# A change to a kernel

A Trainium2 kernel in raw Bass. Each change is traced through the code before it is run; then its result is given, and at the end why.

## The inputs

From the reference program:

~~~python
D_MODEL = 1024
BATCH = 1
SEQ = 512
DEPTH = 2
HEAD_DIM = 64
GROUP_HEADS = 4
GROUP_WIDTH = GROUP_HEADS * HEAD_DIM
N_MIXERS = 4
MIX_WIDTH = N_MIXERS * GROUP_WIDTH
DIFF_HALF = HEAD_DIM // 2
MLSTM_CHUNK = 64
MLSTM_CONV = 4
HGRN_KEY = 64
HGRN_CHUNK = 16
NSA_KV_DIM = HEAD_DIM
CMP_LEN = 32
CMP_STRIDE = 16
SEL_BLOCK = 64
SEL_TOPK = 16
WINDOW = 512
Q_BLOCK = 128
N_GROUPS = 4
EXPERTS_PER_GROUP = 8
TOPK_IN_GROUP = 2
D_EXPERT = 256
EPS = 1e-6
NEG_INF = -1e30
LB_FLOOR = 1e-30
F32 = jnp.float32
IN_WIDTHS = (
    GROUP_WIDTH, GROUP_WIDTH, GROUP_WIDTH,
    GROUP_WIDTH, GROUP_WIDTH, GROUP_WIDTH, GROUP_HEADS, GROUP_HEADS, GROUP_WIDTH,
    GROUP_HEADS * HGRN_KEY, GROUP_HEADS * HGRN_KEY, GROUP_WIDTH, GROUP_WIDTH,
    GROUP_WIDTH, 6 * NSA_KV_DIM, 3 * GROUP_HEADS,
)
IN_COLS = sum(IN_WIDTHS)
kernel_name = "hymba_style_diffattn_mlstm_hgrn2_nsa_hmoe"
~~~

The reference program's inputs, by name, type and shape:

~~~text
x: float32 [1, 512, 1024]
norm_mix: float32 [2, 1024]
norm_ffn: float32 [2, 1024]
w_in: float32 [2, 1024, 3476]
w_out: float32 [2, 1024, 1024]
diff_q_gain: float32 [2, 32]
diff_k_gain: float32 [2, 32]
diff_lambda: float32 [2, 4, 32]
diff_sub_gain: float32 [2, 4, 64]
mlstm_conv: float32 [2, 4, 512]
mlstm_gate_bias: float32 [2, 2, 4]
mlstm_out_gain: float32 [2, 4, 64]
hgrn_lower_bounds: float32 [2, 256]
hgrn_out_gain: float32 [2, 4, 64]
nsa_cmp_pos: float32 [2, 2, 32, 64]
nsa_cmp_w1: float32 [2, 2, 2048, 64]
nsa_cmp_w2: float32 [2, 2, 64, 64]
nsa_q_gain: float32 [2, 64]
nsa_k_gain: float32 [2, 3, 64]
nsa_out_gain: float32 [2, 4, 64]
moe_w_group: float32 [2, 1024, 4]
moe_b_group: float32 [2, 4]
moe_w_expert: float32 [2, 1024, 32]
moe_b_expert: float32 [2, 32]
moe_w_gate: float32 [2, 4, 8, 1024, 256]
moe_w_up: float32 [2, 4, 8, 1024, 256]
moe_w_down: float32 [2, 4, 8, 256, 1024]
~~~

## The kernel

This version passes the check below. Parts that the changes do not touch are left out, as marked.

~~~python
import math
from contextlib import ExitStack
import numpy as np
import concourse.bass as bass
from concourse import mybir
F32 = mybir.dt.float32
I32 = mybir.dt.int32
ALU = mybir.AluOpType
ACT = mybir.ActivationFunctionType
AX = mybir.AxisListType
LAYERS, SEQ, DIM = 2, 512, 1024
P = 128
NC = SEQ // P
KD = DIM // P
# ... lines 15 to 21 left out
NCMP = (SEQ - CMP_LEN) // CMP_STRIDE + 1
CW32 = NCMP + 1
EXPERTS, GROUPS, PER_GROUP, FF = 32, 4, 8, 256
# ... lines 25 to 30 left out
W_IN = [(2824, 384), (1800, 512), (2312, 512), (768, 512), (1540, 260), (1280, 260), (0, 512), (3208, 268),
# ... lines 32 to 45 left out
Y_AT = (AQ, BV, CI, DQ)
LOADS = len(W_IN) + 2
R_NK, R_BG, R_BE, R_LAM, RW = 0, 192, 196, 228, 356
# ... lines 49 to 55 stand in the diff
for _h in range(HEADS):
    for _c in range(2):
        MAPS.append((("h", 2 * _h + _c), 2 + _h // 2, ALL, AV + HD * _h, _h, _h))
for _h in range(HEADS):
    for _c in range(2):
        MAPS.append((("q", 4 + _h // 2), 6 + _c, slice(HD * (_h % 2), HD * (_h % 2 + 1)), (VS, VW)[_c],
# ... lines 62 to 69 left out
     [(("q", 6), ("gain", 3))], [(("q", 7), ("gain", 4))]]
ST = 1808
SLOTS = 64
# ... lines 73 to 82 stand in the diff
        if k + 1 < PAIRED // 2:
            out += [("S", i) for i in UNITS[k + 1]]
        elif k + 1 < len(UNITS) and (k + 1 - PAIRED // 2) % 2 == 0:
# ... lines 86 to 93 left out
def psum_plan():
    at, used, turn = {}, [0] * 8, {}
    rings = {"tiles": (0, 1, 2), "side": (3, 4, 5, 6, 7), "all": tuple(range(8))}
    def add(ring, key):
        banks = rings[ring]
        b = banks[turn.get(ring, 0) % len(banks)]
        turn[ring] = turn.get(ring, 0) + 1
        at[key] = (b, used[b])
        used[b] += 1
    ends = []
    for l in range(LAYERS):
# ... lines 105 to 132 left out
        for h in range(HEADS):
            for s in range(NC):
                add("side", (l, "ms", h, s))
            add("side", (l, "mo", h))
        for k in range(KD):
            add("all", (l, "qk", k))
        add("all", (l, "cs"))
        for kind, i in attention_order():
# ... lines 141 to 149 stand in the diff
                if b == 1:
                    add("all", (l, "rt"))
        add("all", (l, "rk"))
        add("all", (l, "rb"))
        ends.append(tuple(used))
    return at, ends
class Steps:
    def __init__(self, eng, own):
        self.eng, self.own, self.n = eng, own, {}
    def count(self, ins, sem):
        ins.then_inc(sem, 1)
        self.n[id(sem)] = self.n.get(id(sem), 0) + 1
        return self.n[id(sem)]
    def then(self, ins, sem=None):
        sem = self.own if sem is None else sem
        self.eng.wait_ge(sem, self.count(ins, sem))
def build(nc, d, out):
    ctx = ExitStack()
    with ctx:
        def sb(name, shape, dt=F32):
            return ctx.enter_context(nc.sbuf_tensor(name, shape, dt))
        def sem(name):
            return ctx.enter_context(nc.semaphore(name))
        X = sb("X", [P, NC, DIM])
        K = sb("K", [P, KW_ALL])
        R = sb("R", [P, RW])
        C = sb("C", [P, CW])
        M = sb("area", [P, 44112])
        st = sb("stats", [P, ST])
        def area(a, shape):
            n = int(np.prod(shape))
            v = M[:, a:a + n]
            if len(shape) == 2:
                v = v.rearrange("p (a b) -> p a b", a=shape[0])
            if len(shape) == 3:
                v = v.rearrange("p (a b c) -> p a b c", a=shape[0], b=shape[1])
            return v
        tok = area(0, [NC, DIM])
        hT = area(40016, [KD, SEQ])
        Pn = area(4096, [NC, PW])
        wring = area(13392, [2, KD, 512])
# ... lines 191 to 219 left out
        U = M[:, 2048:4096].rearrange("p (a v i) -> p a v i", a=2, v=HD)
        decay = M[:, 25680:27728].rearrange("p (a v i) -> p a v i", a=2, v=HD)
        ysq = area(0, [NC, GW])
        msq = area(25184, [NC, HD])
        Y = [Pn[:, :, a:a + GW] for a in Y_AT]
        wgu = [area(a, [2, KD, FF]) for a in (0, 6144, 25680)] + [X[:, :, :].rearrange("p c (k f) -> p (c k f)", f=FF)
# ... lines 226 to 233 stand in the diff
        actT = area(12700, [2, P])
        rt = area(12956, [NC, 36])
        wr = area(13100, [KD, 36])
        rtmp = area(37968, [16 * EXPERTS])
        hots = area(38480, [NC, 2 * EXPERTS])
        hots8 = area(38480, [2 * NC, EXPERTS])
        rk = area(38736, [NC + 1, EXPERTS])
        nblk = area(38896, [EXPERTS])
        bend = area(38928, [EXPERTS])
        bst = area(38960, [EXPERTS])
        hg = area(21584, [2, 512])
        hgT = area(22608, [2, 4, P])
        sil = area(23632, [2, 2 * P])[0:SLOTS]
# ... lines 247 to 255 stand in the diff
        index = sb("index", [P, 2, 2], I32)
        psum = [ctx.enter_context(nc.psum_tensor(f"bank{i}", [P, 512], F32)) for i in range(8)]
        at, ends = psum_plan()
        at_st = [0]
        def small(*shape):
            n = int(np.prod(shape))
# ... lines 262 to 270 left out
        ms, rs = small(152), small(152)
# ... lines 272 to 279 left out
        rbest, rsecond, rmark, gprob, rx1 = (small(NC) for _ in range(5))
        ghot, rx0 = small(NC, GROUPS), small(NC, GROUPS)
        hot1, hot2, l8 = (small(NC, PER_GROUP) for _ in range(3))
        rx = (rx0, rx1)
        group_logits = Hv.rearrange("p c (g e) -> p c g e", g=GROUPS)
        rank, blk, quot = (small(2 * NC) for _ in range(3))
        ebf = small(TABW)
        which = small(2 * NC)
        wait = small(TABW)[0:1, :].bitcast(I32)
        oblk8 = small(2 * NC, EXPERTS)
# ... lines 290 to 296 stand in the diff
        s = {n: sem(n) for n in names}
        full = [sem(f"bank_full{i}") for i in range(8)]
        free = [sem(f"bank_free{i}") for i in range(8)]
        x_in = [sem(f"x_in{c}") for c in range(NC)]
        yc_in = [sem(f"yc_in{c}") for c in range(NC)]
        w_in_sem = [sem(f"w_in{i}") for i in range(2)]
        moe = [{n: sem(f"{n}_{l}") for n in """tr_full tr_copied gu_full silu_done act_ready turned_full actT_ready
            y_full y_copied gather0 gather1 scatter0 scatter1 gather_index scatter_index""".split()
                + [f"{n}{i}" for n in ("gu_in", "dn_in") for i in range(RING)]}
               for l in range(LAYERS)]
        h_rows = nc.dram_tensor("h_rows", (2 * SEQ, 512), F32, kind="Internal").ap()
        m_rows = nc.dram_tensor("m_rows", (HEADS, SEQ), F32, kind="Internal").ap()
        x_rows = nc.dram_tensor("x_rows", (SEQ, DIM), F32, kind="Internal").ap()
        y_rows = nc.dram_tensor("y_rows", (4 * SEQ, 512), F32, kind="Internal").ap()
        def take(eng, key):
            b, n = at[key]
            if n:
                eng.wait_ge(free[b], n)
            return psum[b]
        def filled(ins, key):
            ins.then_inc(full[at[key][0]], 1)
        def ready(eng, key):
            b, n = at[key]
            eng.wait_ge(full[b], n + 1)
            return psum[b]
        def release(ins, key):
            ins.then_inc(free[at[key][0]], 1)
        def copied(eng, key):
            b, n = at[key]
            eng.wait_ge(free[b], n + 1)
        def x_ready(eng, l, c=NC - 1):
            if l:
                eng.wait_ge(s["x_new"], NC * (l - 1) + c + 1)
# ... lines 330 to 336 stand in the diff
        def slot(e, u):
            return e % RING if isinstance(e, int) else PEEL % RING + u
        def blocks(eng, more, step):
            for e in range(PEEL):
                step(e, e % 2, e // RING + 1)
            with eng.Fori(0, more) as turn:
# ... lines 343 to 365 left out
        def _(sp):
            for c in range(NC):
                sp.dma_start(X[:, c, :], d["x"][P * c:P * (c + 1), :]).then_inc(x_in[c], 16)
            sp.dma_start(K[:, :], d["constants"]).then_inc(s["const_in"], 16)
            def load_in(l, n):
# ... lines 371 to 382 left out
                sp.dma_start(wring[:, j % 2, :, 0:w], src).then_inc(w_in_sem[j % 2], 16)
            def gate_up(l, e, u, x, emptied):
                m = moe[l]
                if emptied is not None:
                    sp.wait_ge(m["gu_full"], emptied)
                i = slot(e, u)
                for j, name in enumerate(("moe_w_gate", "moe_w_up")):
                    sp.dma_start(wgu[i][:, j],
                                 d[name][l, x].rearrange("e (p k) f -> p (e k) f", p=P)).then_inc(m[f"gu_in{i}"], 16)
            def down(l, e, u, x, emptied):
                m = moe[l]
                if emptied is not None:
                    sp.wait_ge(m["y_full"], emptied)
                i = slot(e, u)
                sp.dma_start(wdn[i][:, :, :], d["moe_w_down"][l, x].rearrange("e (p k) f -> p (e k) f", p=P)) \
                    .then_inc(m[f"dn_in{i}"], 16)
            def fixed(e):
                return slice(e, e + 1)
            def load_first(l):
                for e in range(3):
# ... lines 403 to 422 stand in the diff
                m = moe[l]
                for e in range(RING, PEEL):
                    gate_up(l, e, e % 2, fixed(e), e - RING + 1)
                    if e > RING:
                        down(l, e - 1, (e - 1) % 2, fixed(e - 1), e - RING)
                down(l, PEEL - 1, 1, fixed(PEEL - 1), PEEL - RING)
                more = pairs(sp, l)
                with sp.Fori(0, more) as turn:
                    for u in range(2):
                        e = turn * 2 + (PEEL + u)
                        x = bass.ds(sp.value_load(ebt[0:1, bass.ds(e, 1)], min_val=0, max_val=EXPERTS - 1), 1)
                        emptied = sp.value_load(wait[0:1, bass.ds(e, 1)], min_val=PEEL - RING + 1, max_val=BLOCKS)
# ... lines 435 to 440 left out
                sp.dma_start(X[:, :, :], x_rows.rearrange("(c p) n -> p c n", p=P)).then_inc(s["x_back"], 16)
# ... lines 442 to 449 left out
            for l in range(LAYERS):
                if l:
                    x_ready(sp, l)
                sp.dma_start(R[:, :], d["rows"][l:l + 1, :].to_broadcast([P, RW])).then_inc(s["par_in"], 16)
                sp.dma_start(C[:, :], d["columns"][l]).then_inc(s["par_in"], 16)
                for n in range(LOADS):
                    if l == 0 or n >= 2:
                        load_in(l, n)
                    if n == 1:
                        for i in range(2):
                            sp.dma_start(w1[:, i], d["nsa_cmp_w1"][l, i].rearrange("(j p) m -> p j m", p=P)) \
                                .then_inc(s["w1_in"], 16)
                        for j in range(2):
                            sp.dma_start(w2[HD * j:HD * (j + 1), j, :], d["nsa_cmp_w2"][l, j]).then_inc(s["w1_in"], 16)
                    if n == 7:
                        sp.wait_ge(s["gate_r"], l + 1)
                        sp.dma_start(m_rows, gM[:, :]).then_inc(s["m_out"], 16)
                        sp.wait_ge(s["m_out"], 16 * (l + 1))
                        sp.dma_start(gMb[:, :, :], m_rows.rearrange("(o h) n -> o h n", o=1).to_broadcast([P, HEADS, SEQ])) \
                            .then_inc(s["m_in"], 16)
                    if n == 6:
                        ready(sp, (l, "ho", NC - 1, 1))
                        sp.dma_start(bias[:, :, :], d["alibi"].rearrange("p (n m) -> p n m", n=8)) \
                            .then_inc(s["bias_in"], 16)
                for k in range(KD):
                    ready(sp, (l, "yt", k))
                sp.dma_start(wr[:, :, 0:GROUPS], d["moe_w_group"][l].rearrange("(p k) n -> p k n", p=P)) \
                    .then_inc(s["wr_in"], 16)
                sp.dma_start(wr[:, :, GROUPS:], d["moe_w_expert"][l].rearrange("(p k) n -> p k n", p=P)) \
# ... lines 479 to 487 stand in the diff
                x_ready(sp, LAYERS, c)
                sp.dma_start(out[P * c:P * (c + 1), :], X[:, c, :]).then_inc(s["out_done"], 16)
            sp.wait_ge(s["out_done"], 16 * NC)
        @block.tensor
        def _(pe):
# ... lines 493 to 500 left out
            def loaded(j):
                pe.wait_ge(w_in_sem[j % 2], 16 * (j // 2 + 1))
# ... lines 503 to 518 left out
            def compress_hidden(l):
                pe.wait_ge(s["w1_in"], 64 * (l + 1))
# ... lines 521 to 527 left out
                pe.wait_ge(s["pos_sum"], l + 1)
# ... lines 529 to 671 left out
            def router_rows(l, c):
                for j in range(2):
                    copied(pe, (l, "wo", c, j))
                for i in range(2):
# ... lines 676 to 678 left out
                    filled(last, (l, "h2", c, i))
                if c == 1:
                    take(pe, (l, "rt"))
            def router(l, c):
                t = psum[at[(l, "rt")][0]]
                pe.wait_ge(s["wr_ready"], l + 1)
# ... lines 685 to 692 stand in the diff
                t = take(pe, (l, "rk"))
                pe.wait_ge(s["sel_ready"], l + 1)
                one = K[:, K_IOTA + PER_GROUP - 1:K_IOTA + PER_GROUP].to_broadcast([P, P])
                def counts(c, n):
                    return t[:, EXPERTS * c:EXPERTS * (c + n)]
                pe.matmul(counts(0, 1), K[:, K_UP:K_UP + P], selsum[:, 0, :], start=True, stop=True)
                pe.matmul(counts(1, NC), one, selsum[:, 0, :].rearrange("p (o e) -> p o e", o=1)
                          .to_broadcast([P, NC, EXPERTS]), start=True, stop=False)
                for i in range(1, NC):
                    last = pe.matmul(counts(i + 1, NC - i), one, selsum[:, i, :].rearrange("p (o e) -> p o e", o=1)
                                     .to_broadcast([P, NC - i, EXPERTS]), start=False, stop=False)
                last = pe.matmul(counts(1, NC - 1), K[:, K_UP:K_UP + P], selsum[:, 1:, :].rearrange("p c e -> p (c e)"),
# ... lines 705 to 714 stand in the diff
                m = moe[l]
                more = pairs(pe, l)
                for i in range(8):
# ... lines 718 to 725 left out
                def down(e, u, n):
                    static = isinstance(e, int)
                    pe.wait_ge(m["actT_ready"], e + 1)
                    i = slot(e, u)
                    pe.wait_ge(m[f"dn_in{i}"], n * 16)
                    if not static or e >= 2:
                        pe.wait_ge(m["y_copied"], e - 1)
                    for k in range(2):
                        for j in range(2):
                            last = pe.matmul(psum[6 + u][SLOTS * j:SLOTS * (j + 1), :],
                                             actT[:, u, SLOTS * k:SLOTS * (k + 1)],
                                             wdn[i][:, k, 512 * j:512 * (j + 1)], start=(k == 0), stop=(k == 1),
                                             tile_position=(0, SLOTS * j))
                    last.then_inc(m["y_full"], 1)
                def step(e, u, n):
# ... lines 741 to 758 left out
                    pe.wait_ge(s["const_in"], 16)
# ... lines 760 to 771 left out
            pe.wait_ge(s["const_in"], 16)
            for l in range(LAYERS):
# ... lines 774 to 828 left out
                attend(l)
                for k in YT_ORDER:
                    pe.wait_ge(s["y_ready"], 2 * l + 1 + k // 6)
# ... lines 832 to 847 stand in the diff
                        router(l, c - 2)
                router_rows(l, NC - 1)
                router(l, NC - 2)
# ... lines 851 to 854 left out
        def _(pool):
            last_h_row, last_y_row = pool.to_reg(2 * SEQ - 1), pool.to_reg(4 * SEQ - 1)
            for l in range(LAYERS):
                m = moe[l]
                ready(pool, (l, "rt"))
# ... lines 860 to 866 stand in the diff
                    pool.wait_ge(s["route_ready"], l + 1)
                    pool.wait_ge(m[sig], done)
                    return index[:, i, u:u + 1]
                def gather(e, u):
                    static = isinstance(e, int)
                    pool.wait_ge(s["route_ready"], l + 1)
# ... lines 873 to 879 left out
                def scatter(e, u):
                    static = isinstance(e, int)
                    pool.wait_ge(s["route_ready"], l + 1)
# ... lines 883 to 898 left out
        def _(act):
            sc = Steps(act, s["act_own"])
            def squares(l):
                for c in range(NC):
                    x_ready(act, l, c)
                    act.activation(tok[:, c, :], X[:, c, :], ACT.Square, accum_out=ms[:, c:c + 1]).then_inc(s["ss"], 1)
# ... lines 905 to 920 stand in the diff
            def evens(l, name, col):
                for k in range(0, KD, 2):
                    t = ready(act, (l, name, k))
                    release(act.activation(hT[:, k, :], t[:, :], ACT.Copy, scale=C[:, col + k:col + k + 1]),
                            (l, name, k))
            def qk_tiles(l, k):
                t = ready(act, (l, "qk", k))
                for where, gain in QK_COPIES[k]:
                    ins = act.activation(qk_tile(where), t[:, :], ACT.Copy, scale=gain_column(gain))
                release(ins, (l, "qk", k))
            def copies(l, g, first, end):
                for kind, a, n, what, c in TILES[g][first:end]:
                    key = ptile(l, g, kind, what, c)
                    t = ready(act, key)
                    if kind == "n":
                        ins = act.activation(Pn[:, c, what:what + n], t[:, 0:n], ACT.Copy)
                    elif what[0] == "m":
                        ins = act.activation(mraw[:, int(what[1]), 3:], t[:, :], ACT.Copy)
                    else:
                        ins = act.activation(hqf[:, int(what[1]), :], t[:, :], ACT.Copy)
# ... lines 941 to 943 left out
            def experts(l):
                m = moe[l]
                more = pairs(act, l)
                def outputs(e, u):
# ... lines 948 to 950 left out
                    act.activation(ysb[:, u, :], psum[6 + u][:, :], ACT.Copy).then_inc(m["y_copied"], 1)
                def step(e, u, _):
# ... lines 953 to 956 left out
                    act.activation(sil[:, u, :], psum[2 + u][0:SLOTS, 0:FF], ACT.Silu).then_inc(m["silu_done"], 1)
# ... lines 958 to 962 left out
            act.wait_ge(s["const_in"], 16)
            for l in range(LAYERS):
                squares(l)
                root(l, 0, ms[:, 0:NC])
                act.wait_ge(s["par_in"], 32 * (l + 1))
# ... lines 968 to 977 left out
                act.activation(kk[:, :, :], hqf[:, 2:4, :], ACT.Sigmoid, scale=-1.0).then_inc(s["hsig"], 1)
# ... lines 979 to 1020 left out
                for j in range(P // HB):
                    t = ready(act, (l, "hu", j))[:, :].rearrange("p (a c v) -> p a v c", a=2, c=NC)
                    if j < P // HB - 1:
                        ins = act.activation(U[:, :, :, j + 1::4], t, ACT.Copy)
                    else:
                        ins = act.activation(U[:, :, :, 4::4], t[:, :, :, 0:NC - 1], ACT.Copy)
# ... lines 1027 to 1046 left out
                act.activation(gcol[:, 1], gcol[:, 1], ACT.Exp, scale=-1.0).then_inc(s["en_d"], 1)
                def head(h):
                    for c in range(NC):
# ... lines 1050 to 1054 left out
                        act.activation(E[:, c % 2, 0:n], D[:, c % 2, 0:n], ACT.Exp, scale=-1.0).then_inc(s["me"], 1)
# ... lines 1056 to 1072 left out
                for k in range(len(UNITS) + 1):
                    for i in UNITS[k] if k < len(UNITS) else ():
# ... lines 1075 to 1078 left out
                        act.activation(prob[:, i % 4, 0:n], negS[:, i % 4, 0:n], ACT.Exp, scale=-1.0,
                                       bias=nmax[:, i:i + 1], accum_out=psumcol[:, i:i + 1]).then_inc(s["exp_done"], 1)
# ... lines 1081 to 1091 left out
                for i in range(2):
                    act.wait_ge(s["rt_x"], 2 * l + i + 1)
                    a = rx[i]
                    act.activation(a, a, ACT.Exp).then_inc(s["rt_e"], 1)
                experts(l)
        @block.vector
        def _(dve):
# ... lines 1099 to 1103 left out
            def normalise(l):
                dve.wait_ge(s["ss"], NC * (2 * l + 1))
                dve.tensor_scalar(ms[:, 0:NC], ms[:, 0:NC], 1.0 / DIM, EPS, ALU.mult, ALU.add).then_inc(s["mean"], 1)
                inv_root(l, 0, ms[:, 0:NC])
                for c in range(NC):
                    ins = dve.tensor_scalar(tok[:, c, :], X[:, c, :], rs[:, c:c + 1], None, ALU.mult)
# ... lines 1110 to 1116 stand in the diff
                dve.tensor_scalar(a, a, 1.0 / DIM, EPS, ALU.mult, ALU.add).then_inc(s["mean"], 1)
                dve.wait_ge(s["root"], ROOTS * l + 7 + c)
                dve.reciprocal(rs[:, c:c + 1], a).then_inc(s["rows_scale"], 1)
            def odds(l, name, col):
                for k in range(1, KD, 2):
# ... lines 1122 to 1124 left out
            def qk_tiles(l, k):
                t = ready(dve, (l, "qk", k))
                for where, gain in QK_COPIES[k]:
                    ins = dve.tensor_scalar(qk_tile(where), t[:, :], gain_column(gain), None, ALU.mult)
# ... lines 1129 to 1133 left out
            def position_sums(l):
                dve.wait_ge(s["w1_in"], 64 * (l + 1))
                then(mul(posx, w1, C[:, C_POS:C_POS + 32].rearrange("p (j i o) -> p j i o", j=2, o=1)
                         .to_broadcast([P, 2, 16, HD])))
                dve.tensor_reduce(posw[:, :, :], posx.rearrange("p j i m -> p j m i"), AX.X, ALU.add) \
                    .then_inc(s["pos_sum"], 1)
            def compress_inputs(l):
# ... lines 1141 to 1143 left out
                for j in range(2):
                    src = t[HD * j:HD * (j + 1), :]
                    dve.tensor_copy(kcT[0:HD, j, :], src)
                    ins = dve.tensor_copy(kcT[HD:P, j, 0:SEQ - 1], src[:, 1:])
                release(ins, key)
            def mul(o, a, c):
                return dve.tensor_tensor(o, a, c, ALU.mult)
# ... lines 1151 to 1161 left out
            def query_squares(l):
# ... lines 1163 to 1166 left out
                dve.tensor_scalar(ms[:, 64:96], ms[:, 64:96], 1.0 / HD, EPS, ALU.mult, ALU.add).then_inc(s["mean"], 1)
# ... lines 1168 to 1216 left out
            def compress_keys(l):
                t = ready(dve, (l, "ck"))
                for o in range(2):
                    ins = dve.tensor_scalar(KcT[:, o, 0:NCMP], t[:, 0:NCMP], K[:, K_MASK + 4 + o:K_MASK + 5 + o], None,
                                            ALU.mult)
                release(ins, (l, "ck"))
            def compressed_scores(l):
# ... lines 1224 to 1230 left out
                dve.tensor_tensor(Sc, Sc,
                                  cmx.rearrange("p (a o) -> p a o", o=1).to_broadcast([P, 16, NCMP]),
                                  ALU.subtract).then_inc(s["cs_x"], 1)
# ... lines 1234 to 1253 left out
            def attend(l):
                dve.wait_ge(s["bias_in"], 16 * (l + 1))
                prob, negS = scratch(l)
                def negated(i):
# ... lines 1258 to 1262 left out
                    release(dve.tensor_tensor_reduce(
                        out=negS[:, i % 4, 0:n], in0=t[:, 0:n], in1=bias[:, MAPS[m][4], SEQ - n:SEQ],
                        scale=-1.0, scalar=3e38, op0=ALU.add, op1=ALU.min, accum_out=nmax[:, i:i + 1]),
                        (l, "S", i))
                def mix(i):
# ... lines 1268 to 1272 left out
                    dve.scalar_tensor_tensor(prob[:, i % 4, 0:n], prob[:, (i + 1) % 4, 0:n], f, prob[:, i % 4, 0:n],
                                             ALU.mult, ALU.add).then_inc(s["mixed"], 1)
# ... lines 1275 to 1318 left out
            def gate_rows(l):
# ... lines 1320 to 1326 left out
                dve.scalar_tensor_tensor(gMt[:, :], gM[:, :], -1.0, gM[:, :], ALU.mult, ALU.min).then_inc(s["gate_a"], 1)
# ... lines 1328 to 1344 left out
            def mlstm_weights(l, h):
                dve.wait_ge(s["m_in"], 16 * (l + 1))
                def weights(c):
# ... lines 1348 to 1355 left out
                    mul(w[:, 0:P], w[:, 0:P], caus).then_inc(s["w_ready"], 1)
                for c in range(NC):
# ... lines 1358 to 1361 left out
                    dve.tensor_scalar(D[:, c % 2, 0:n], gMb[:, h, c * P:SEQ], gcol[:, 0, c, h:h + 1], 0.0,
                                      ALU.subtract, ALU.max).then_inc(s["md"], 1)
# ... lines 1364 to 1382 left out
            def lower_bound_exponents(l):
# ... lines 1384 to 1386 left out
                dve.tensor_tensor(lbx[:, :, :], x, m.rearrange("p (o t) -> p o t", o=1).to_broadcast([P, 2, 2]),
                                  ALU.subtract).then_inc(s["lb_a"], 1)
# ... lines 1389 to 1403 left out
            def hgrn_gates(l):
# ... lines 1405 to 1414 left out
                dve.tensor_scalar(Xe[:, :, :], Xe[:, :, :], LN_SPLIT, 1.0, ALU.mult, ALU.min).then_inc(s["hF"], 1)
                dve.wait_ge(s["hF"], l + 1)
            def hgrn_levels(l):
# ... lines 1418 to 1433 left out
                for lev in range(1, LEVELS + 2):
# ... lines 1435 to 1455 left out
                    mul(kt[:, :, :], kk[:, :, :], Xe[:, :, :]).then_inc(s["hqk"], 1)
# ... lines 1457 to 1461 left out
                mul(qt[:, :, :], hqf[:, 0:2, :], qt[:, :, :]).then_inc(s["hq_in"], 1)
# ... lines 1463 to 1501 left out
            def route(l):
                t = ready(dve, (l, "rt"))
                dve.wait_ge(s["rows_scale"], NC * (l + 1))
# ... lines 1505 to 1512 left out
                def first_best(v, n, best, hot):
                    then(dve.tensor_reduce(best, v, AX.X, ALU.max))
                    then(dve.tensor_tensor(hot, v, col(best, n), ALU.is_equal))
                    then(mul(hot, hot, desc[:, :, PER_GROUP - n:].to_broadcast([P, NC, n])))
                    then(dve.tensor_reduce(rmark, hot, AX.X, ALU.max))
# ... lines 1518 to 1526 stand in the diff
                first_best(l8, PER_GROUP, rbest, hot1)
# ... lines 1528 to 1538 stand in the diff
                               gh4)
                then(last)
                dve.tensor_tensor(selsum[:, :, :], hots[:, :, 0:EXPERTS], hots[:, :, EXPERTS:], ALU.add) \
                    .then_inc(s["sel_ready"], 1)
# ... lines 1543 to 1548 stand in the diff
                copied(dve, (l, "rk"))
                thr = K[:, K_THR + 1:K_THR + 8].rearrange("p (o n) -> p o n", o=1)
                def up(v, n):
                    return v.rearrange("p (a o) -> p a o", o=1).to_broadcast([v.shape[0], v.shape[1], n])
                cmp = rtmp[:, 0:7 * EXPERTS].rearrange("p (a b) -> p a b", b=7)
                then(dve.tensor_tensor(cmp, up(rk[:, NC, :], 7), thr.to_broadcast([P, EXPERTS, 7]), ALU.is_gt))
# ... lines 1555 to 1564 left out
                dve.tensor_reduce(rank, oslot[:, :, 0:EXPERTS], AX.X, ALU.add)
                then(dve.tensor_reduce(blk, oblk8, AX.X, ALU.add))
                c8 = rtmp[:, 0:56].rearrange("p (a b) -> p a b", b=7)
                then(dve.tensor_tensor(c8, up(rank, 7), thr.to_broadcast([P, 8, 7]), ALU.is_ge))
                then(dve.tensor_reduce(quot, c8, AX.X, ALU.add))
                dve.tensor_tensor(which, which, quot, ALU.add)
# ... lines 1571 to 1582 stand in the diff
                then(dve.tensor_tensor(eb, be.rearrange("p (o e) -> p o e", o=1).to_broadcast([1, more, EXPERTS]),
                                       up(K[0:1, K_BLK:K_BLK + more], EXPERTS), ALU.is_le))
                then(dve.tensor_reduce(ebf[0:1, EXPERTS:BLOCKS], eb, AX.X, ALU.add))
                then(dve.tensor_scalar(ebf[0:1, EXPERTS:BLOCKS], ebf[0:1, EXPERTS:BLOCKS], float(EXPERTS - 1), None,
                                       ALU.min))
                then(dve.tensor_tensor(rtmp[0:1, 0:more // 2 - 1], be[:, EXPERTS - 1:].to_broadcast([1, more // 2 - 1]),
                                       K[0:1, K_BLK + 2:K_BLK + more:2], ALU.is_gt))
# ... lines 1590 to 1607 stand in the diff
                gain = C[:, C_NF:C_NF + KD].rearrange("p (j k o) -> p k j o", j=2, o=1) \
                    .to_broadcast([P, 4, 2, SLOTS])
                def tokens(e, u):
# ... lines 1611 to 1617 left out
                def step(e, u, _):
# ... lines 1619 to 1622 left out
                    mul(act_rows[:, u, :], sil[:, u, :], psum[2 + u][SLOTS:P, 0:FF]).then_inc(m["act_ready"], 1)
# ... lines 1624 to 1629 left out
                dve.wait_ge(s["x_back"], 16 * (l + 1))
                for c in range(NC):
                    dve.wait_ge(yc_in[c], 16 * (l + 1))
                    for j, w in enumerate((gprob, rx[1])):
                        ins = dve.scalar_tensor_tensor(X[:, c, :], yc[:, c, DIM * j:DIM * (j + 1)], w[:, c:c + 1],
# ... lines 1635 to 1637 left out
                    ins.then_inc(s["x_new"], 1)
            then(dve.memset(KcT[:, :, NCMP:], 0.0))
            dve.wait_ge(s["const_in"], 16)
            for l in range(LAYERS):
# ... lines 1642 to 1644 left out
                dve.wait_ge(s["par_in"], 32 * (l + 1))
# ... lines 1646 to 1678 left out
                for k in range(1, KD, 2):
                    qk_tiles(l, k)
                compressed_scores(l)
# ... lines 1682 to 1697 stand in the diff
                experts(l)
_NAMED = ["x", "w_in", "w_out", "nsa_cmp_w1", "nsa_cmp_w2", "moe_w_group", "moe_w_expert",
          "moe_w_gate", "moe_w_up", "moe_w_down"]
def _constants():
    p = np.arange(P)
# ... lines 1703 to 1720 left out
    k[:, K_SEG:K_SEG + SEQ] = np.arange(SEQ) % HB != 0
    k[:, K_IOTA:K_IOTA + PER_GROUP] = np.arange(PER_GROUP, 0, -1)
    k[:, K_SLOT:K_SLOT + P] = np.arange(P) % SLOTS
    k[:, K_BLK:K_BLK + TABW] = np.arange(TABW)
    k[:, K_THR:K_THR + 8] = SLOTS * np.arange(8)
# ... lines 1726 to 1733 stand in the diff
    k[:, K_WAIT:K_WAIT + TABW] = np.where(turn < PEEL + 2, np.maximum(turn - RING + 1, 0), turn - 1)
    for i in range(6):
        k[:, K_MASK + i] = p // HALF == i if i < 4 else p // HD == i - 4
    d = (p[:, None] + (SEQ - P) - np.arange(SEQ)[None, :]).astype(np.float32)
    al = np.stack([np.where(d >= 0, -sl * d, np.float32(NEG)) for sl in np.concatenate([diff, nsa])], 1)
# ... lines 1739 to 1774 left out
~~~

## The check

Each version is built for the chip and then run in the instruction-level simulator with its race detector on. The run must end, and the outputs must be finite and agree with the reference within bounds. A version can fail by a data race, a semaphore race, a deadlock, NaN or inf, wrong values, a read of memory that it has not written, or a refusal by the build. The simulator fills memory that was never written with NaN and refuses most reads of bytes that still belong to an earlier tile.

## Change 1, to the kernel above

~~~diff
--- before.py
+++ after.py
@@ -49,7 +49,7 @@
 C_NM, C_NF, C_CONV, C_POS, C_LB, C_GB, C_QK, C_OG, CW = 0, 8, 16, 32, 64, 68, 70, 75, 83
 K_ID, K_LVL, K_CAUS, K_CMPB, K_CMPV, K_SEG, K_IOTA = (
     0, 128, 896, 1024, 1520, 1644, 2156)
-K_SLOT, K_BLK, K_THR, K_UP, K_FOLD, K_T2, K_T4, K_HALF, K_OOB, K_MASK, K_WAIT, KW_ALL = (
+K_SLOT, K_BLK, K_THR, K_UP, K_FOLD, K_TOK, K_BASE, K_HALF, K_OOB, K_MASK, K_WAIT, KW_ALL = (
     2164, 2292, 2344, 2352, 2480, 2544, 2552, 2560, 2561, 2562, 2568, 2620)
 MAPS = []
 ALL = slice(0, P)
@@ -73,10 +73,13 @@
 BLOCKS = 48
 TABW = BLOCKS + 4
 OUTSIDE = 8192
+SECOND = 1024
 PEEL = 32
 RING = 7
 WOFF = [0, 512, 896, 1152]
 ROOTS = 10
+def halves(l):
+    return (1, 0) if (l * LOADS + len(W_IN)) % 2 else (0, 1)
 def attention_order():
     out = []
     for k in range(-1, len(UNITS) + 2):
@@ -141,9 +144,11 @@
             add("all", (l, kind, i))
         for k in YT_ORDER:
             add("all", (l, "yt", k))
+        early, late = halves(l)
         for c in range(NC):
-            for j in range(2):
-                add("all", (l, "wo", c, j))
+            add("all", (l, "wo", c, early))
+        for c in range(NC):
+            add("all", (l, "wo", c, late))
             for b in (c - 1, c) if c == NC - 1 else (c - 1,) if c else ():
                 for i in range(2):
                     add("all", (l, "h2", b, i))
@@ -226,8 +231,8 @@
                                                                   .rearrange("p (j k f) -> p j k f", j=2, f=FF)] + \
             [area(a, [2, KD, FF]) for a in (31824, 40016, 17488)]
         wdn = [area(a, [2, DIM]) for a in (4096, 10240, 29776, 13392, 35920, 37968, 15440)]
-        h2n = area(31824, [NC, DIM])
-        h2T = area(21584, [KD, SEQ])
+        h2n = area(23632, [2, DIM])
+        h2T = area(21584, [KD, 2 * P])
         gi = area(12288, [TABW]).bitcast(I32)
         si = area(12340, [TABW]).bitcast(I32)
         ebt = area(12392, [TABW])[0:1, :].bitcast(I32)
@@ -247,9 +252,9 @@
         act_rows = area(24144, [2, 2 * P])[0:SLOTS]
         ysb = area(24656, [2, 512])
         oslot = area(22608, [2 * NC, P])
-        oblk = area(23632, [2 * NC, 3, TABW])
-        selsum = area(24880, [NC, EXPERTS])
-        tab = area(25008, [3, TABW])
+        oblk = area(39136, [2 * NC, TABW])
+        selsum = area(39008, [NC, EXPERTS])
+        tab = area(39552, [4, TABW])
         yc = area(25680, [NC, 2 * DIM])
         ident = K[:, K_ID:K_ID + P]
         caus = K[:, K_CAUS:K_CAUS + P]
@@ -290,7 +295,7 @@
         tmp = oblk8[:, 0:HEADS, :].rearrange("p a b -> p (a b)")
         posw = oblk8[:, HEADS:2 * HEADS, :].rearrange("p (j a) b -> p j (a b)", j=2)
         assert at_st[0] <= ST
-        names = """pos_sum m_out m_in x_out x_back wr_ready hg_zero rows_scale h2_ready h2_out sel_ready ob_ready route_ready x_new const_in par_in w1_in bias_in wr_in out_done
+        names = """routed count_ready pos_sum m_out m_in x_out x_back wr_ready hg_zero rows_scale h2_ready h2_out sel_ready ob_ready route_ready x_new const_in par_in w1_in bias_in wr_in out_done
             act_own dve_own ss mean root h_ready qkn_ready ck_n cs_x cs_e cs_p mixed gsig exp_done
             lam_d lam_e conv_m silu_m gate_a gate_b gate_r en_d vm_ready md me w_ready
             lb_a lb_b hsig hF hln hx he hqk hst hq_in u_zero y_ready rt_x rt_e""".split()
@@ -330,7 +335,7 @@
             else:
                 eng.wait_ge(x_in[c], 16)
         def pairs(eng, l):
-            eng.wait_ge(s["route_ready"], l + 1)
+            eng.wait_ge(s["count_ready"], l + 1)
             return eng.value_load(ebt[0:1, BLOCKS:BLOCKS + 1], min_val=1, max_val=(BLOCKS - PEEL) // 2)
         def gathered(e, u):
             return 16 * (e // 2 + 1) if isinstance(e, int) else e * 8 + (16 - 8 * u)
@@ -403,20 +408,25 @@
                     gate_up(l, e, e % 2, fixed(e), None)
                     down(l, e, e % 2, fixed(e), None)
                 down(l, 4, 0, fixed(4), None)
+                gate_up(l, 4, 0, fixed(4), None)
+                ready(sp, (l, "wo", NC - 1, halves(l)[0]))
+                down(l, 3, 1, fixed(3), None)
+                down(l, 6, 0, fixed(6), None)
             def park(l):
                 for c in range(NC):
                     for j in range(2):
                         copied(sp, (l, "wo", c, j))
                     sp.dma_start(x_rows[P * c:P * (c + 1), :], X[:, c, :]).then_inc(s["x_out"], 16)
-                down(l, 3, 1, fixed(3), None)
+                    sp.wait_ge(s["h2_ready"], NC * l + c + 1)
+                    sp.dma_start(h_rows[2 * P * c:2 * P * (c + 1), :].rearrange("(p t) n -> p (t n)", t=2), h2n[:, c % 2, :]) \
+                        .then_inc(s["h2_out"], 16)
             def load_second(l):
+                ready(sp, (l, "wo", NC - 1, halves(l)[1]))
+                gate_up(l, 5, 1, fixed(5), None)
                 sp.wait_ge(s["x_out"], 16 * NC * (l + 1))
                 gate_up(l, 3, 1, fixed(3), None)
-                sp.wait_ge(s["h2_out"], 16 * (l + 1))
-                gate_up(l, 4, 0, fixed(4), None)
-                gate_up(l, 5, 1, fixed(5), None)
+                sp.wait_ge(moe[l]["gather0"], 16)
                 gate_up(l, 6, 0, fixed(6), None)
-                down(l, 6, 0, fixed(6), None)
                 sp.wait_ge(s["route_ready"], l + 1)
                 down(l, 5, 1, fixed(5), None)
             def load_experts(l):
@@ -479,9 +489,6 @@
                     .then_inc(s["wr_in"], 16)
                 load_first(l)
                 park(l)
-                sp.wait_ge(s["h2_ready"], l + 1)
-                sp.dma_start(h_rows.rearrange("(c p t) n -> p c (t n)", p=P, t=2), h2n[:, :, :]) \
-                    .then_inc(s["h2_out"], 16)
                 load_second(l)
                 load_experts(l)
             for c in range(NC):
@@ -685,8 +692,10 @@
                 for i in range(2):
                     copied(pe, (l, "h2", c, i))
                 for k in range(KD):
-                    last = pe.matmul(t[:, 36 * c:36 * c + 36], h2T[:, k, c * P:(c + 1) * P], wr[:, k, :],
+                    last = pe.matmul(t[:, 36 * c:36 * c + 36], h2T[:, k, c % 2 * P:(c % 2 + 1) * P], wr[:, k, :],
                                      start=(k == 0), stop=(k == KD - 1))
+                if c < NC - 2:
+                    last.then_inc(s["routed"], 1)
                 if c == NC - 1:
                     filled(last, (l, "rt"))
             def route(l):
@@ -705,10 +714,10 @@
                                  start=False, stop=True)
                 filled(last, (l, "rk"))
                 t = take(pe, (l, "rb"))
-                pe.wait_ge(s["ob_ready"], l + 1)
                 for i in range(2 * NC):
-                    last = pe.matmul(t[:, 0:3 * TABW], oslot[:, i, :],
-                                     oblk[:, i, :, :].rearrange("p a b -> p (a b)"),
+                    if i % NC == 0:
+                        pe.wait_ge(s["ob_ready"], 2 * l + i // NC + 1)
+                    last = pe.matmul(t[:, 0:TABW], oslot[:, i, :], oblk[:, i, :],
                                      start=(i == 0), stop=(i == 2 * NC - 1))
                 filled(last, (l, "rb"))
             def experts(l):
@@ -832,16 +841,20 @@
                     turned(l, "yt", k, Y[k // 2][:, :, (k % 2) * P:(k % 2 + 1) * P])
                 for k in range(KD):
                     copied(pe, (l, "yt", k))
-                for j in range(2):
-                    loaded(l * LOADS + len(W_IN) + j)
+                def out_tile(c, j):
+                    w = wring[:, (l * LOADS + len(W_IN) + j) % 2]
+                    t = take(pe, (l, "wo", c, j))
+                    for k in range(KD):
+                        last = pe.matmul(t[:, :], hT[:, k, c * P:(c + 1) * P], w[:, k, :],
+                                         start=(k == 0), stop=(k == KD - 1))
+                    filled(last, (l, "wo", c, j))
+                early, late = halves(l)
+                loaded(l * LOADS + len(W_IN) + early)
                 for c in range(NC):
-                    for j in range(2):
-                        w = wring[:, (l * LOADS + len(W_IN) + j) % 2]
-                        t = take(pe, (l, "wo", c, j))
-                        for k in range(KD):
-                            last = pe.matmul(t[:, :], hT[:, k, c * P:(c + 1) * P], w[:, k, :],
-                                             start=(k == 0), stop=(k == KD - 1))
-                        filled(last, (l, "wo", c, j))
+                    out_tile(c, early)
+                loaded(l * LOADS + len(W_IN) + late)
+                for c in range(NC):
+                    out_tile(c, late)
                     if c:
                         router_rows(l, c - 1)
                     if c > 1:
@@ -860,7 +873,7 @@
                 pool.memset(hg[:, :, :], 0.0).then_inc(s["hg_zero"], 1)
                 pool.wait_ge(s["hg_zero"], l + 1)
                 more = pairs(pool, l)
-                pool.wait_ge(s["h2_out"], 16 * (l + 1))
+                pool.wait_ge(s["h2_out"], 16 * NC * (l + 1))
                 def column(table, i, e, u, sig, n):
                     pool.tensor_copy(index[:, i, u:u + 1], table[:, bass.ds(e, 1)]).then_inc(m[sig], 1)
                     done = pool.to_reg(n)
@@ -905,16 +918,19 @@
             def rows_norm(l, c):
                 for j in range(2):
                     copied(act, (l, "wo", c, j))
-                act.activation(h2n[:, c, :], X[:, c, :], ACT.Square, accum_out=ms[:, c:c + 1]).then_inc(s["ss"], 1)
+                if c >= 2:
+                    act.wait_ge(s["h2_out"], 16 * (NC * l + c - 1))
+                act.activation(h2n[:, c % 2, :], X[:, c, :], ACT.Square, accum_out=ms[:, c:c + 1]).then_inc(s["ss"], 1)
                 t = ready(act, (l, "h2", c, 0))
-                release(act.activation(h2T[:, 0:4, c * P:(c + 1) * P], t[:, :].rearrange("p (k n) -> p k n", k=4),
+                if c >= 2:
+                    act.wait_ge(s["routed"], 2 * l + c - 1)
+                release(act.activation(h2T[:, 0:4, c % 2 * P:(c % 2 + 1) * P], t[:, :].rearrange("p (k n) -> p k n", k=4),
                                        ACT.Copy), (l, "h2", c, 0))
                 root(l, 6 + c, ms[:, c:c + 1])
                 act.wait_ge(s["rows_scale"], NC * l + c + 1)
-                ins = act.activation(h2n[:, c, :].rearrange("p (k q) -> p k q", k=KD),
-                                     X[:, c, :].rearrange("p (q k) -> p k q", k=KD), ACT.Copy, scale=rs[:, c:c + 1])
-                if c == NC - 1:
-                    ins.then_inc(s["h2_ready"], 1)
+                act.activation(h2n[:, c % 2, :].rearrange("p (k q) -> p k q", k=KD),
+                               X[:, c, :].rearrange("p (q k) -> p k q", k=KD), ACT.Copy, scale=rs[:, c:c + 1]) \
+                    .then_inc(s["h2_ready"], 1)
             def root(l, u, a):
                 act.wait_ge(s["mean"], ROOTS * l + u + 1)
                 act.activation(a, a, ACT.Sqrt).then_inc(s["root"], 1)
@@ -1110,7 +1126,9 @@
                 ins.then_inc(s["h_ready"], 1)
             def rows_norm(l, c):
                 t = ready(dve, (l, "h2", c, 1))
-                release(dve.tensor_copy(h2T[:, 4:8, c * P:(c + 1) * P], t[:, :].rearrange("p (k n) -> p k n", k=4)),
+                if c >= 2:
+                    dve.wait_ge(s["routed"], 2 * l + c - 1)
+                release(dve.tensor_copy(h2T[:, 4:8, c % 2 * P:(c % 2 + 1) * P], t[:, :].rearrange("p (k n) -> p k n", k=4)),
                         (l, "h2", c, 1))
                 a = ms[:, c:c + 1]
                 dve.wait_ge(s["ss"], NC * (2 * l + 1) + c + 1)
@@ -1518,9 +1536,6 @@
                     then(dve.tensor_tensor(hot, hot, col(rmark, n), ALU.is_equal))
                 first_best(rt[:, :, 0:GROUPS], GROUPS, rbest, ghot)
                 dve.tensor_tensor(rx[0], rt[:, :, 0:GROUPS], col(rbest, GROUPS), ALU.subtract).then_inc(s["rt_x"], 1)
-                dve.wait_ge(s["rt_e"], 2 * l + 1)
-                then(dve.tensor_reduce(gprob, rx[0], AX.X, ALU.add))
-                then(dve.reciprocal(gprob, gprob))
                 gh4 = ghot.rearrange("p c (g o) -> p c g o", o=1).to_broadcast([P, NC, GROUPS, PER_GROUP])
                 then(mul(group_logits[:, :, :, :], rt[:, :, GROUPS:].rearrange("p c (g e) -> p c g e", g=GROUPS), gh4))
                 then(dve.tensor_reduce(l8, group_logits[:, :, :, :].rearrange("p c g e -> p c e g"), AX.X, ALU.add))
@@ -1528,11 +1543,6 @@
                 then(dve.scalar_tensor_tensor(l8, hot1, -3e38, l8, ALU.mult, ALU.add))
                 first_best(l8, PER_GROUP, rsecond, hot2)
                 dve.tensor_tensor(rx[1], rsecond, rbest, ALU.subtract).then_inc(s["rt_x"], 1)
-                dve.wait_ge(s["rt_e"], 2 * l + 2)
-                then(dve.tensor_scalar(rbest, rx[1], 1.0, None, ALU.add))
-                then(dve.reciprocal(rbest, rbest))
-                then(mul(gprob, gprob, rbest))
-                then(mul(rx[1], rx[1], gprob))
                 for i, hot in enumerate((hot1, hot2)):
                     last = mul(hots[:, :, EXPERTS * i:EXPERTS * (i + 1)].rearrange("p c (g e) -> p c g e", g=GROUPS),
                                hot.rearrange("p c (o e) -> p c o e", o=1).to_broadcast([P, NC, GROUPS, PER_GROUP]),
@@ -1543,6 +1553,13 @@
                 then(mul(oblk8, hots8[:, :, :], K[:, K_BLK:K_BLK + EXPERTS].rearrange("p (o e) -> p o e", o=1)
                          .to_broadcast([P, 2 * NC, EXPERTS])))
                 then(dve.tensor_reduce(which, oblk8, AX.X, ALU.add))
+                dve.wait_ge(s["rt_e"], 2 * (l + 1))
+                dve.tensor_reduce(gprob, rx[0], AX.X, ALU.add)
+                then(dve.tensor_scalar(rbest, rx[1], 1.0, None, ALU.add))
+                dve.reciprocal(gprob, gprob)
+                then(dve.reciprocal(rbest, rbest))
+                then(mul(gprob, gprob, rbest))
+                then(mul(rx[1], rx[1], gprob))
                 t = ready(dve, (l, "rk"))
                 release(dve.tensor_copy(rk[:, :, :].rearrange("p a b -> p (a b)"), t[:, 0:(NC + 1) * EXPERTS]),
                         (l, "rk"))
@@ -1571,12 +1588,14 @@
                 then(dve.scalar_tensor_tensor(blk, quot, 1.0, blk, ALU.min, ALU.mult))
                 then(dve.tensor_tensor(blk, blk, which, ALU.add))
                 then(dve.scalar_tensor_tensor(rank, quot, -float(SLOTS), rank, ALU.mult, ALU.add))
-                dve.tensor_tensor(oslot[:, :, :], K[:, K_SLOT:K_SLOT + P].rearrange("p (o n) -> p o n", o=1)
-                                  .to_broadcast([P, 8, P]), up(rank, P), ALU.is_equal)
-                then(dve.tensor_tensor(oblk[:, :, 2, :], K[:, K_BLK:K_BLK + TABW].rearrange("p (o n) -> p o n", o=1)
-                                       .to_broadcast([P, 8, TABW]), up(blk, TABW), ALU.is_equal))
-                mul(oblk[:, :, 0, :], oblk[:, :, 2, :], up(K[:, K_T2:K_T2 + 8], TABW))
-                mul(oblk[:, :, 1, :], oblk[:, :, 2, :], up(K[:, K_T4:K_T4 + 8], TABW)).then_inc(s["ob_ready"], 1)
+                for n in range(2):
+                    r = slice(NC * n, NC * (n + 1))
+                    dve.tensor_tensor(oslot[:, r, :], K[:, K_SLOT:K_SLOT + P].rearrange("p (o n) -> p o n", o=1)
+                                      .to_broadcast([P, NC, P]), up(rank[:, r], P), ALU.is_equal)
+                    then(dve.tensor_tensor(oblk[:, r, :], K[:, K_BLK:K_BLK + TABW].rearrange("p (o n) -> p o n", o=1)
+                                           .to_broadcast([P, NC, TABW]), up(blk[:, r], TABW), ALU.is_equal))
+                    mul(oblk[:, r, :], oblk[:, r, :], up(K[:, K_TOK + NC * n:K_TOK + NC * (n + 1)], TABW)) \
+                        .then_inc(s["ob_ready"], 1)
                 more = BLOCKS - EXPERTS
                 eb = rtmp[0:1, 0:more * EXPERTS].rearrange("p (b e) -> p b e", e=EXPERTS)
                 be = bend[0:1, :]
@@ -1590,18 +1609,21 @@
                 then(dve.tensor_reduce(ebf[0:1, BLOCKS:BLOCKS + 1], rtmp[0:1, 0:more // 2 - 1], AX.X, ALU.add))
                 then(dve.tensor_scalar(ebf[0:1, BLOCKS:BLOCKS + 1], ebf[0:1, BLOCKS:BLOCKS + 1], 1.0, None, ALU.add))
                 dve.tensor_copy(wait, K[0:1, K_WAIT:K_WAIT + TABW])
-                dve.tensor_copy(ebt[0:1, EXPERTS:BLOCKS + 1], ebf[0:1, EXPERTS:BLOCKS + 1])
+                dve.tensor_copy(ebt[0:1, EXPERTS:BLOCKS + 1], ebf[0:1, EXPERTS:BLOCKS + 1]) \
+                    .then_inc(s["count_ready"], 1)
                 t = ready(dve, (l, "rb"))
-                release(dve.tensor_copy(tab[:, :, :].rearrange("p a b -> p (a b)"), t[:, 0:3 * TABW]), (l, "rb"))
+                v, second, absent, row = t[:, 0:TABW], tab[:, 0, :], tab[:, 1, :], tab[:, 2, :]
+                dve.tensor_scalar(absent, v, 0.5, K[:, K_OOB:K_OOB + 1], ALU.is_lt, ALU.mult)
+                then(dve.tensor_scalar(second, v, float(SECOND) + 0.5, None, ALU.is_gt))
+                release(dve.scalar_tensor_tensor(row, second, -float(SECOND), v, ALU.mult, ALU.add), (l, "rb"))
                 copied(dve, (l, "rb"))
-                then(dve.tensor_scalar(tab[:, 2, :], tab[:, 2, :], -1.0, 1.0, ALU.mult, ALU.add))
-                then(dve.tensor_scalar(tab[:, 2, :], tab[:, 2, :], K[:, K_OOB:K_OOB + 1],
-                                       K[:, K_HALF:K_HALF + 1], ALU.mult, ALU.add))
-                for i in range(2):
-                    last = dve.tensor_tensor(tab[:, i, :], tab[:, i, :], tab[:, 2, :], ALU.add)
-                then(last)
-                dve.tensor_copy(gi, tab[:, 0, :])
-                dve.tensor_copy(si, tab[:, 1, :]).then_inc(s["route_ready"], 1)
+                dve.tensor_scalar(second, second, 2.0, K[:, K_HALF:K_HALF + 1], ALU.mult, ALU.subtract)
+                then(dve.tensor_scalar(row, row, 2.0, K[:, K_BASE:K_BASE + 1], ALU.mult, ALU.add))
+                dve.tensor_tensor(tab[:, 3, :], row, absent, ALU.add)
+                then(dve.scalar_tensor_tensor(second, row, 2.0, second, ALU.mult, ALU.add))
+                then(dve.tensor_tensor(second, second, absent, ALU.add))
+                dve.tensor_copy(gi, tab[:, 3, :])
+                dve.tensor_copy(si, second).then_inc(s["route_ready"], 1)
             def experts(l):
                 m = moe[l]
                 more = pairs(dve, l)
@@ -1682,16 +1704,19 @@
                 attend(l)
                 output_norms(l)
                 odds(l, "yt", C_OG)
+                def add_out(c, j):
+                    t = ready(dve, (l, "wo", c, j))
+                    x = X[:, c, 512 * j:512 * j + 512]
+                    release(dve.tensor_tensor(x, x, t[:, :], ALU.add), (l, "wo", c, j))
+                early, late = halves(l)
                 for c in range(NC):
-                    for j in range(2):
-                        t = ready(dve, (l, "wo", c, j))
-                        x = X[:, c, 512 * j:512 * j + 512]
-                        release(dve.tensor_tensor(x, x, t[:, :], ALU.add), (l, "wo", c, j))
-                    if c == 0:
-                        dve.wait_ge(s["wr_in"], 32 * (l + 1))
-                        mul(wr[:, :, :], wr[:, :, :], C[:, C_NF:C_NF + KD].rearrange("p (k o) -> p k o", o=1)
-                            .to_broadcast([P, KD, 36])).then_inc(s["wr_ready"], 1)
-                    else:
+                    add_out(c, early)
+                dve.wait_ge(s["wr_in"], 32 * (l + 1))
+                mul(wr[:, :, :], wr[:, :, :], C[:, C_NF:C_NF + KD].rearrange("p (k o) -> p k o", o=1)
+                    .to_broadcast([P, KD, 36])).then_inc(s["wr_ready"], 1)
+                for c in range(NC):
+                    add_out(c, late)
+                    if c:
                         rows_norm(l, c - 1)
                 rows_norm(l, NC - 1)
                 route(l)
@@ -1726,8 +1751,8 @@
     k[:, K_UP:K_UP + P] = s_ < t_
     k[:, K_FOLD:K_FOLD + SLOTS] = s_ % SLOTS == np.arange(SLOTS)[None, :]
     token = P * (np.arange(2 * NC) // 2)[None, :] + s_
-    k[:, K_T2:K_T2 + 2 * NC] = 2 * token
-    k[:, K_T4:K_T4 + 2 * NC] = 4 * token + 2 * (np.arange(2 * NC) % 2)[None, :]
+    k[:, K_TOK:K_TOK + 2 * NC] = token + 1 + SECOND * (np.arange(2 * NC) % 2)[None, :]
+    k[:, K_BASE] = p // SLOTS - 2
     k[:, K_HALF] = p // SLOTS
     k[:, K_OOB] = OUTSIDE + p
     turn = np.arange(TABW)
~~~

### Trace

**Step 1. Hunks in order.**
- Constants: `K_T2, K_T4` become `K_TOK, K_BASE`. Adds `SECOND` and `halves(l)`.
- `psum_plan`: four early `wo` tiles, then the late ones interleaved with `h2`.
- Areas: `h2n` becomes [2, 1024] at 23632, `h2T` [8, 256] at 21584. `oblk`, `selsum` and `tab` move to 39008..39760.
- Semaphores: `routed` and `count_ready` are new, and `pairs` waits on `count_ready`.
- SP: weight loads are reordered. `park` stores `h2n` per chunk with `h2_out` +16, and the single store is removed.
- PE: router columns, `routed`, `ob_ready` in halves, `out_tile`.
- Pool: waits for `h2_out` 16*NC*(l+1).
- ACT and DVE `rows_norm`: ring of two, new waits.
- Route: `gprob` work moved, `oblk` and `tab` arithmetic rewritten, `add_out` reordered, constants rewritten.

**Step 2. Space and overlays.** `h2T` spans 21584..23632 and `h2n` 23632..25680, together the old `h2T` range. `selsum` is 39008..39136, `oblk` (8*52=416) 39136..39552, `tab` (208) 39552..39760. `bst` ends at 38992 and `hT` starts at 40016. `wdn[5]` covers 37968..40016, but `down(l, 5, ...)` follows `sp.wait_ge(s["route_ready"], l + 1)`, by which time the PE has filled `rb` and DVE has consumed it. Pool clears `hg` (21584..22608) only after `ready(pool, (l, "rt"))`, behind every `h2T` read. `sil`, `act_rows` and `ysb` overlay `h2n`; their first writes follow a gather, and the gather follows `h2_out` at 64(l+1).

**Step 3. Are the weight slots free when reloaded?** `halves` picks the j whose (base + j) is even, so early always reads `wring` slot 0, 13392..17488. `wdn[3]` (13392) and `wdn[6]` (15440) lie there and are loaded after `ready(sp, (l, "wo", NC - 1, halves(l)[0]))`. `wgu[6]` (17488..21584) is slot 1 and `wgu[5]` is `hT`; both come after the last late tile is full. `wgu[4]` (31824) no longer holds `h2n`, and its load follows all `yt` fills. `wgu[3]` is X: `park` waits for `h2_ready` 4l+4, and ACT's last read of X carries that increment. ACT's wait on `rows_scale` also puts the h2(c,1) transpose before it. These closures hold.

**Step 4. PSUM order.** With x the first bank: early x..x+3, L0 x+4, L1 x+5, h2(0) x+6 and x+7, L2 x, h2(1) x+1 and x+2, rt x+3, L3 x+4, h2(2) x+5 and x+6, h2(3) x+7 and x, rk x+1, rb x+2. PE takes them in this same order. L2 needs early 0 released, which DVE does before any late tile. h2(3,0) needs h2(0,1) released by DVE's `rows_norm(l, 0)`. No cycle appears.

**Step 5. `routed`.** PE increments it at c=0 and c=1. For l=0, chunk 2 waits for 1 and chunk 3 for 2; for l=1, 3 and 4. `router(l, 0)` is issued before `router_rows(l, 2)`, and `router(l, 1)` before `router_rows(l, 3)`. Both `h2T` copies are therefore protected, and PE does not wait on a copy that itself needs a later router matmul.

**Step 6. `h2_out`, the ring of two.** The writer is `act.activation(h2n[:, c % 2, :], X[:, c, :], ACT.Square, ...)`, guarded for c>=2 by `act.wait_ge(s["h2_out"], 16 * (NC * l + c - 1))`. The reader is SP's DMA out of `h2n[:, c % 2, :]`, `.then_inc(s["h2_out"], 16)`. For l=0:
- c=0: ACT raises `h2_ready` to 1, and SP issues store 0.
- c=1: ACT writes half 1 without waiting for `h2_out` and raises `h2_ready` to 2. SP issues `x_rows` for chunk 1 and then store 1. Nothing on SP waits for store 0 to finish.
- c=2: ACT waits for `h2_out` >= 16.

Can store 1 help meet that 16? Its issue needs only `h2_ready` >= 2, `copied` tiles and queue order. ACT has already signalled 2 before it reaches the wait, so both stores can be in flight on one semaphore. The Trainium skill's DMA page says SP completion is not FIFO: each participating engine posts its own +1, and two DMAs in flight on one semaphore let the first threshold pass before the first DMA has landed. Sixteen can be, say, 10 from store 0 and 6 from store 1. ACT's Square then writes half 0 while store 0 may still be reading it.

**Step 7. Does another wait order the two stores?** Between them SP runs `copied(sp, (l, "wo", 1, j))`, the `x_out` store and the wait for `h2_ready` 2. `x_out` is waited on only in `load_second`. ACT's other waits before the write are `wo` copies, which say nothing of stores. The suspicion is not closed. At c=3 the wait is 32: store 2 is issued after `h2_ready` 3 while store 1 may still be open, so the same mixture is possible. For l=1, 80 and 96 behave alike. Pool's 16*NC*(l+1) is the full total and is sound.

**Step 8. Is `gather0` similar?** `sp.wait_ge(moe[l]["gather0"], 16)` could meet an increment from gather 2 only if that gather were issued before gather 0 landed. Both use the same `hg` half, but the gather's guard lines are left out. The semaphore is per layer and per half. No fault shows in the printed lines, and gather 0 needs none of the loads behind this wait.

**Step 9. `count_ready` and `ob_ready`.** The `wait` copy precedes the counted `ebt` copy on DVE, so `pairs` sees both. Pool still waits for `route_ready` before using `gi` or `si`. `ob_ready` gets two increments per layer, and PE waits for 2l+1 and 2l+2 at i=0 and i=4, matching r = 0..3 and 4..7.

**Step 10. Table values.** v = token + 1 + 1024*second. Token 0 as second gives 1025 > 1024.5, and a first choice gives at most 512. row = 2(token+1) + half - 2 = 2*token + half. The scatter index is 2*row + 2*second - half = 4*token + 2*second + half. An absent slot gives at least 8188, past 2047. K_TOK and K_BASE have columns 2544..2551 and 2552. DVE reads one PSUM tensor per instruction. In the weights, `gprob` is reduced, then a counted and waited operation follows, then its reciprocal, so each read is behind a wait. The values hold.

**Step 11. Weighing.** Placement, PSUM order, `routed` and the arithmetic close. What stays open is `h2_out`: ACT's partial thresholds can be met by increments of different, mutually unordered stores. The overwrite of `h2n` under an open store is the data race behind it, but the unsound wait comes first and exists on every schedule. The forecast is that a semaphore race on `h2_out` is reported at chunk 2 of layer 0. The remaining doubt is whether the detector treats stores on one SP queue as ordered.

Verdict before the run: it fails with a semaphore race (chance of passing: 13 in 100).

### Result

The version failed with a semaphore race.

~~~text
SemaphoreRace: SP (I-124) increments semaphore 111:h2_out from 16 to 32 and is not ordered after Activation (I-8034)'s wait for it >= 16, which can be met by SP (I-119) (incremented it to 16) and also by this update: on hardware the wait may pass after either.
~~~

## Trying a fix

Step 6 found this fault. SP (I-124) is store 1 of `h2n`, raising `h2_out` from 16 to 32; SP (I-119) is store 0; Activation (I-8034) is the chunk 2 wait for 16. `park` must issue each store only after the previous one's full count.

~~~diff
--- before.py
+++ after.py
@@ -419,4 +419,6 @@
                     sp.dma_start(x_rows[P * c:P * (c + 1), :], X[:, c, :]).then_inc(s["x_out"], 16)
                     sp.wait_ge(s["h2_ready"], NC * l + c + 1)
+                    if c:
+                        sp.wait_ge(s["h2_out"], 16 * (NC * l + c))
                     sp.dma_start(h_rows[2 * P * c:2 * P * (c + 1), :].rearrange("(p t) n -> p (t n)", t=2), h2n[:, c % 2, :]) \
                         .then_inc(s["h2_out"], 16)
~~~

Store c now follows the increments of stores 0 to c - 1, so store 1 cannot help meet the wait for 16, nor store 2 the wait for 32; layer 1 behaves alike at 80 and 96. Store 3 already follows ACT's last wait. No cycle arises, because an issued store needs nothing behind SP's new wait. The remaining risk is a second fault hidden by this report, in the left-out gather guards or the rewritten tables. Chance of passing: 85 in 100.

The patched version passed the check.

The run confirms that ordering each store after the previous one's full count closes the race at every `h2_out` threshold; the patched version was not run on a chip. The patch cures the fault but gives up the overlap of successive `h2n` stores. The wait before store 3 is more than ACT's thresholds need. A semaphore per chunk, as `x_in` has, would be another place to mend. No run tested any hunk alone.

## Why change 1 failed

The deciding rule is that, among DMA stores on one semaphore, an increment which a wait did not count is safe only when it is ordered after that wait or after the increments that it counted. The Trainium skill's DMA page gives the ground: SP completion is not FIFO. Before the change, one `h2n` store per layer was waited for at its full count, and ACT reused no half. A chip could be harmed: ACT's Square may overwrite a half that its store still reads, putting wrong rows in `h_rows` (not run).

The trace in hindsight. The forecast was right. Steps 6 and 7 decided it, and both hold: nothing on SP waited for one store to complete before the next was issued. Recounted, the thresholds are 16 and 32 in layer 0, 80 and 96 in layer 1. The result settles the doubt in step 11: the checker does not take two stores on the SP queue as completing in order. Step 8 left the gather guards open, as their lines are left out. The patched version keeps that `gather0` wait and passed the check.

To carry over. When one DMA store is split into several on one semaphore, check every wait below the full total: if a later store can be issued before that wait has passed and before the stores that the wait counts are known complete, its increments can help meet that wait, even from the same queue.
